# A change to a kernel

A Trainium2 kernel in raw Bass. Each change is traced through the code before it is run; then its result is given, and at the end why.

## The inputs

From the reference program:

~~~python
D_MODEL = 1024
BATCH = 1
SEQ = 512
DEPTH = 2
GRID_W = 64
CTX_LEN = 256
N_MIXERS = 2
N_ATTN_LAYERS = (DEPTH + N_MIXERS - 1) // N_MIXERS
N_RET_LAYERS = DEPTH // N_MIXERS
HEAD_DIM = 64
N_HEADS = D_MODEL // HEAD_DIM
N_KV_HEADS = N_HEADS // 4
GQA_GROUP = N_HEADS // N_KV_HEADS
WINDOW = 128
ATTN_BLOCK = 128
ATTN_PROJ = (N_HEADS + 2 * N_KV_HEADS) * HEAD_DIM
RET_HEADS = D_MODEL // 256
RET_QK_DIM = D_MODEL // RET_HEADS
RET_V_DIM = 2 * D_MODEL // RET_HEADS
RET_VWIDTH = 2 * D_MODEL
RET_CHUNK = 128
RET_PROJ = 2 * D_MODEL + 2 * RET_VWIDTH
D_FF = -(-8 * D_MODEL // (3 * 256)) * 256
ROPE_BASE = 10000.0
EPS = 1e-6
NEG_INF = -1e30
N_GROUPS = 4
GROUP_W = D_MODEL // N_GROUPS
HEADS = 4
HEAD_DIM_2 = GROUP_W // HEADS
CHUNK = 128
DIFF_QK = HEAD_DIM_2 // 2
ROT_HALF = DIFF_QK // 2
ROPE_THETA = 10000.0
Q_BLOCK = 128
D_FF_2 = 2816
G_AU, G_AV, G_BX, G_BB, G_BC, G_CF, G_DQ, G_DK, G_DV = range(9)
IN_COLS = 9 * GROUP_W
KV_COL0 = G_DK * GROUP_W
def setup_inputs(seed=0):
    out = dict(first_inputs(seed))
    for name, value in second_inputs(seed + 1).items():
        if name != "x":
            out[name + "_2"] = value
    return out
def setup_inputs(seed=0):
    import zlib
    import numpy as np
    out = dict(_drawn_inputs(seed))
    spreads = {}
    factors = {'norm1_g': 6.986,
     'norm2_g': 5.839,
     'attn_q_norm': 8.0,
     'attn_k_norm': 8.0,
     'attn_sink': 8.0,
     'ret_gn_g': 8.0,
     'norm1_g_2': 5.331,
     'norm2_g_2': 26.606,
     'gmlp_bs_2': 64.0,
     'lambda_q1_2': 41.89,
     'lambda_k1_2': 5.937,
     'lambda_q2_2': 119.643,
     'lambda_k2_2': 8.0,
     'subln_g_2': 200.0,
     'final_g_2': 23.787,
     'gmlp_ws_2': 2.704}
    for name, (base, spread) in spreads.items():
        noise = np.random.default_rng([zlib.crc32(name.encode()), seed]).standard_normal(out[name].shape)
        drawn = base * np.exp(spread * noise) if base else spread * noise
        out[name] = jnp.asarray(drawn.astype(out[name].dtype))
    for name, factor in factors.items():
        out[name] = (out[name] * factor).astype(out[name].dtype)
    return out
~~~

## The kernel

This version passes the check below. Parts that the changes do not touch are left out, as marked.

~~~python
from contextlib import ExitStack
import concourse.bass as bass
from concourse import mybir
import numpy as np
ALU = mybir.AluOpType
ACT = mybir.ActivationFunctionType
F32 = mybir.dt.float32
F32R = mybir.dt.float32r
BF16 = mybir.dt.bfloat16
AX = mybir.AxisListType.X
P = 128
D = 1024
KT = D // P
S = 512
L = 256
T = S + L
# ... lines 17 to 21 left out
NA = 6 * D // 512
A0 = 4
# ... lines 24 to 26 left out
ALL = ((0, S, 0), (S, T, 1))
# ... lines 28 to 40 left out
    def up(self, name, event, by=1):
        h = self.handle(name)
        self.n[name] += by
        self.values[name, event] = self.n[name]
        return h, by
# ... lines 46 to 48 left out
def plan_units():
    units, first = [], {}
    def add(key, tensor, indices, n):
        first[key] = len(units)
        units.extend((tensor, i, n) for i in indices)
# ... lines 54 to 67 left out
class Memory:
# ... lines 69 to 72 left out
        self.HH = t("HH", [P, KT, T], F32R)
        self.HL = t("HL", [P, KT, T], F32R)
# ... lines 75 to 89 left out
        self.PS = [ctx.enter_context(nc.psum_tensor(f"PS{b}", [P, 1024], F32)) for b in range(4)]
# ... lines 91 to 124 left out
        self.RI = t("RI", [P, T])
    def attention(self):
        t = self.tile
# ... lines 128 to 133 stand in the diff
        self.aRI = t("aRI", [P, T])
        self.aT2 = t("aT2", [P, S])
        self.aKF = t("aKF", [P, T])
        self.aCOS = t("aCOS", [P, S])
        self.aSIN = t("aSIN", [P, S])
        self.aBD = t("aBD", [P, P])
# ... lines 140 to 146 stand in the diff
        self.aMK = t("aMK", [P, 5 * P])
        self.aSK = t("aSK", [P, 16])
        self.aNM = t("aNM", [P, 16])
# ... lines 150 to 199 left out
def bank(ps, m):
    return ps[m // 2][:, 512 * (m % 2):512 * (m % 2) + 512]
def flat(t, a, b):
# ... lines 203 to 208 stand in the diff
    if b > 3:
        return [0, 1]
    return [1 + b] * (b > 0) + [2 + b, 0, 1] + [3 + b] * (b < 3)
def runs(tiles):
    out = []
    for at, k in enumerate(tiles):
        if out and out[-1][2] == 1 and k == out[-1][1] + 1:
            out[-1] = (out[-1][0], out[-1][1], 2)
        else:
            out.append((at, k, 1))
# ... lines 219 to 221 left out
def ada_slots():
    at, v = {}, 0
    for ch in range(CH):
        for j in range(FC):
            at["up", ch, j] = (v, v + 1)
            v += 2
        if ch == 0:
            for m in range(NV - 2 * FT):
                at["down", ch, m] = (v,)
                v += 1
    return at
def tensor_program(PE, M, on, FIRST):
    PS, HH, HL, WH, WL = M.PS, M.HH, M.HL, M.WH, M.WL
    def product(u, dst, src, nk, segs, after=None, ready=None):
        PE.wait_ge(*on("w_lo", u))
        if after:
            PE.wait_ge(*on(*after))
        hi, lo = src
        for k in range(nk):
            if ready:
                PE.wait_ge(*on(ready[0], (*ready[1:], k)))
            for i, (w, h) in enumerate(((WH, hi), (WH, lo), (WL, hi))):
                for a, b, _ in segs:
                    mm = PE.matmul(dst[:, a:b], w[u % 2][:, k * P:(k + 1) * P], h[:, k, a:b],
                                   start=(k == 0 and i == 0), stop=(k == nk - 1 and i == 2))
        mm.then_inc(*on.up("product", u))
    def product_pair(u, dst, segs, ready):
        for v in range(2):
            PE.wait_ge(*on("w_lo", u + v))
        for k in range(KT):
            PE.wait_ge(*on(ready[0], (*ready[1:], k)))
            for v in range(2):
                for i, (w, h) in enumerate(((WH, HH), (WH, HL), (WL, HH))):
                    for a, b, _ in segs:
                        mm = PE.matmul(dst[v][:, a:b], w[(u + v) % 2][:, k * P:(k + 1) * P], h[:, k, a:b],
# ... lines 257 to 263 stand in the diff
            if ready and m == tiles[0]:
# ... lines 265 to 271 stand in the diff
            PE.wait_ge(*on(f"ada_load{half}", (l, nb)))
            if half == 0 and before is not None:
                PE.wait_ge(*on("ada_copied", before))
            for q in range(4):
                mm = PE.matmul(M.acc[32 * q:32 * q + 32, :], M.CAC[:, l // 2, 4 * half + q, :], buf[half][:, q, :],
                               start=(half == 0), stop=(half == 1))
            mm.then_inc(*on.up("ada_sum", (l, nb, half)))
    def ada_turn(l, nb, ev):
# ... lines 280 to 283 left out
        mm.then_inc(*on.up("ada_turned", (l, nb)))
    def before_part(l, nb):
        return (l, nb - 1) if nb else (l - 1, NA - 1) if l else None
    def mean_square(tag, segs, summed):
        if summed:
            for i, t in enumerate((M.WK[2], M.WK[1])):
# ... lines 290 to 308 left out
    def feed_forward(l):
        segs = segments(l)
        gate = "gate_taken" if l < 2 else "gate_taken_conv"
        for ch in range(CH):
            up, down = FIRST["up", l, ch], FIRST["down", l, ch]
            for j in range(FC):
# ... lines 315 to 324 left out
                product(up + 2 * j, PS[0], (HH, HL), KT, segs, free[0])
                product(up + 2 * j + 1, PS[1], (HH, HL), KT, segs, free[1])
            for m in range(KT):
                after = (None, ("up_taken", (l, (ch + 1) * FC - 1)), (gate, (l, (ch + 1) * FC - 1)))[m] if m < 3 else \
                    ("x_down", (l, ch, m - 2))
                product(down + m, PS[m % 2 if m else 2], (M.DH, M.DL), FC, segs, after, ("d_lo", l, ch) if m == 0 else None)
# ... lines 331 to 356 stand in the diff
                b, n = i // 16, i % 16
                kh, ps = M.aK[:, 2 * (n // 8) + n % 2, :, :], PS[n % 2]
                if n == 0:
# ... lines 360 to 362 left out
                for at, k, count in runs(keys(b)):
                    for f in range(2):
                        mm = PE.matmul(ps[:, at * P:(at + count) * P], M.aQS[b % 2][:, n, :], kh[:, f, k * P:(k + count) * P],
                                       start=f == 0, stop=f == 1)
                mm.then_inc(*on.up("a_scores", i))
            i = step - LAG
            if 0 <= i < HEADS:
# ... lines 370 to 375 stand in the diff
                    mm = PE.transpose(PS[2][:, k * P:(k + 1) * P], M.aP[i % 4][:, k * P:(k + 1) * P], M.aID[:, :])
                mm.then_inc(*on.up("a_transposed", i))
            i = step - LAG - 2
            if i >= 0 and i % 2 == 0:
# ... lines 380 to 385 stand in the diff
                for k, kt in enumerate(tiles):
                    for g in range(2):
                        v0 = (2 * (t // 4) + g) * 64
                        mm = PE.matmul(out[64 * g:64 * g + 64, :], M.aV[:, kt, v0:v0 + 64], M.aPT[(i + g) % 4][:, k * P:(k + 1) * P],
                                       start=(k == 0), stop=(k == len(tiles) - 1))
                mm.then_inc(*on.up("a_values", i // 2))
    def retention():
        vb = [bank(PS, m) for m in range(6)]
        for h in range(4):
# ... lines 395 to 398 left out
            else:
                product(u, PS[0], (HH, HL), KT, IMG, after)
                product(u + 1, PS[1], (HH, HL), KT, IMG)
            product(u + 2, PS[2], (HH, HL), KT, ALL)
            product(u + 3, PS[3], (HH, HL), KT, ALL)
            for e in range(2):
                product(u + 4 + e, PS[e][:, 512:1024], (HH, HL), KT, IMG)
# ... lines 406 to 439 left out
            PE.wait_ge(*on("rms", ("r", h)))
            PE.wait_ge(*on("r_gate", (h, 3)))
            for n in range(4):
                half = n % 2
# ... lines 444 to 455 left out
    def mixers(l):
# ... lines 457 to 468 left out
        PE.wait_ge(*on("table", f"mixers{l}"))
# ... lines 470 to 509 left out
        for b in range(3 if n > S else 2):
            nm, k0 = (6, 0) if b < 2 else (2, S)
# ... lines 512 to 546 left out
        last = 2 if n > S else 1
        for t in range(2):
            PE.wait_ge(*on("o_squared", (l, t)))
            PE.wait_ge(*on("d_out", (l, last, 1)))
            PE.wait_ge(*on("d_turned", (l, last, 7)))
# ... lines 552 to 574 left out
def scalar_program(AC, M, on, FIRST, UNITS):
    PS, X, HH, MOD = M.PS, M.X, M.HH, M.MOD
    COPY, SQUARE, IDENT, EXP = ACT.Copy, ACT.Square, ACT.Identity, ACT.Exp
    def refill(u):
        if u >= len(UNITS):
            return
        n = UNITS[u][2]
        AC.wait_ge(*on(f"load{u % 2}", u))
        if u > 1:
            AC.wait_ge(*on("product", u - 2))
        AC.activation(M.WH[u % 2][:, 0:n], M.WR[u % 2][:, 0:n], COPY).then_inc(*on.up("w_hi", u))
    def ada_copy(l, nb, ev):
        AC.wait_ge(*on("ada_sum", (l, nb, 1)))
        if nb:
            AC.wait_ge(*on("ada_turned", (l, nb - 1)))
        AC.activation(ev, M.acc, COPY).then_inc(*on.up("ada_copied", (l, nb)))
    def rsqrt(tag, dst, var, tmp, ready):
        AC.wait_ge(*on(*ready))
        AC.activation(dst, var, ACT.Abs_reciprocal_sqrt, bias=M.EPSC[:, 0:1]).then_inc(*on.up("rsqrt", tag))
        AC.wait_ge(*on("rsqrt", tag))
        AC.activation(tmp, dst, SQUARE, scale=0.5 ** 0.5).then_inc(*on.up("rsqrt_half", tag))
# ... lines 596 to 627 left out
    def feed_forward(l, ada, tag):
# ... lines 629 to 631 left out
        if ada is not None:
            AC.wait_ge(*on("cb_load", ada))
            AC.activation(M.CB[:, :, :], M.CB[:, :, :], ACT.Silu).then_inc(*on.up("cb", ada))
        for ch in range(CH):
            up, down = FIRST["up", l, ch], FIRST["down", l, ch]
            for j in range(FC):
# ... lines 638 to 644 left out
                else:
                    AC.activation(SG[:, 0:n], PS[0][:, 0:n], COPY, scale=M.CW[:, l - 2, jj, 1:2]).then_inc(*on.up("conv_mid", (l, jj)))
# ... lines 647 to 650 left out
                AC.activation(M.DH[:, j, 0:n], HF[:, 0:n], COPY).then_inc(*on.up("d_hi", (l, jj)))
            for m in range(KT):
                refill(down + m + 2)
                if ch == CH - 1 and tag:
                    AC.wait_ge(*on("x_down", (l, ch, m)))
                    if tag == "2a" and m == 0:
                        AC.wait_ge(*on("x_load", 1))
                    if m > 1:
                        AC.wait_ge(*on("square_summed", (tag, m - 2)))
# ... lines 660 to 679 stand in the diff
            AC.activation(dst, raw[:, S:T], COPY).then_inc(*on.up("rope_ctx", n))
            if n < 8:
                continue
            AC.wait_ge(*on("rope", n))
            AC.wait_ge(*on("rope_ctx", n))
            for g in range(2):
                own, other = slice(64 * g, 64 * g + 64), slice(64 - 64 * g, 128 - 64 * g)
                kg = M.aK[:, 2 * half + g, :, :]
# ... lines 688 to 709 stand in the diff
                w = len(keys(b)) * P
                AC.wait_ge(*on("a_max", i))
                AC.wait_ge(*on("a_sink", i))
# ... lines 713 to 716 left out
            i = step - LAG - 3
            if i >= 0 and i % 2 == 0:
                b, t = i // 16, i % 16 // 2
                if t % 4 == 3:
# ... lines 721 to 733 stand in the diff
            u = FIRST["ret"] + 16 * h
            for i in range(4):
                refill(u + 2 + i)
            AC.wait_ge(*on("product", u + 3))
            for a in range(2):
                AC.activation(M.rK[:, a, S:T], PS[2 + a][:, S:T], COPY).then_inc(*on.up("rK_ctx", (h, a)))
# ... lines 740 to 751 left out
            for m in (0, 2, 4):
                AC.activation(M.rV[:, m, :], vb[m], COPY).then_inc(*on.up("rV", (h, m)))
            for e in range(4):
                d = PS[2 - e // 2][:, 512 * (e % 2):512 * (e % 2) + 512]
                AC.wait_ge(*on("r_values", (h, e)))
                AC.activation(M.rO[:, e, :], d, COPY).then_inc(*on.up("r_copied", (h, e)))
# ... lines 758 to 767 left out
            for e in range(4):
                AC.wait_ge(*on("y", (h, e)))
                AC.activation(M.rYH[:, e, :], M.rO[:, e, :], COPY).then_inc(*on.up("y_hi", (h, e)))
# ... lines 771 to 778 left out
    def mixers(l):
# ... lines 780 to 786 left out
        for m in range(nt):
            AC.activation(M.AV[:, m, :], bank(PS, m)[:, 0:L], ACT.Gelu_apprx_tanh).then_inc(*on.up("av_gelu", (l, m)))
        AC.wait_ge(*on("lambda_dots", l))
        AC.activation(M.LAM[:, 0:2], M.LAM[:, 0:2], EXP).then_inc(*on.up("lambda_exp", l))
        for i in range(12):
            refill(u + 4 + i)
            AC.wait_ge(*on("product", u + 2 + i))
            AC.activation(Z[:, i, 0:n], PS[i % 2][:, 0:n], COPY).then_inc(*on.up("z_copied", (l, i)))
        refill(u + 16)
        AC.wait_ge(*on("product", u + 14))
        AC.activation(M.DK[:, 0, :], PS[0][:, 0:T], COPY).then_inc(*on.up("z_copied", (l, 12)))
# ... lines 798 to 800 left out
        for q, t in enumerate((T1, T2)):
            mm = nt // 2
            AC.activation(t[:, 0:mm * L], flat(M.AV, q * mm, (q + 1) * mm), SQUARE).then_inc(*on.up("av_squared", (l, q)))
# ... lines 804 to 806 left out
        AC.activation(M.DK[:, 1, :], PS[1][:, 0:T], COPY).then_inc(*on.up("z_copied", (l, 13)))
        for v in range(2):
            refill(u + 18 + v)
            AC.wait_ge(*on("conv_product", (l, v)))
            AC.activation(T2[:, 0:n], T1[:, 0:n], COPY, scale=M.SW[:, v, 1:2]).then_inc(*on.up("sconv_mid", (l, v)))
        AC.wait_ge(*on("product", u + 17))
        for m in range(6):
            AC.activation(M.DV[:, m, :], bank(PS, m)[:, 0:L], COPY).then_inc(*on.up("dv_copied", (l, m)))
        def features(ms):
            for i, m in enumerate(ms):
                AC.wait_ge(*on("dft_features", (l, m)))
                AC.activation(M.Y[:, i, :, :], PS[i % 2][:, :].rearrange("p (t d) -> p t d", t=2)[:, :, 0:2 * P],
                              COPY).then_inc(*on.up("dft_copied", (l, m)))
        features(range(4))
        AC.wait_ge(*on("sconv", (l, 1)))
        for t, zt in ((0, 0), (1, 1), (2, 4), (3, 5)):
            AC.activation(HH[:, t, 0:n], Z[:, zt, 0:n], COPY).then_inc(*on.up("mix_hi", (l, t)))
        for t in range(2):
            AC.wait_ge(*on("dft_tokens", (l, 0, t)))
            AC.activation(HH[:, 4 + t, 0:S], PS[2 + t][:, 0:S], COPY).then_inc(*on.up("mix_hi", (l, 4 + t, 0) if n > S else (l, 4 + t)))
        if n > S:
            features((4, 5))
            for t in range(2):
                AC.wait_ge(*on("dft_tokens", (l, S, t)))
                AC.activation(HH[:, 4 + t, S:T], PS[2 + t][:, S:T], COPY).then_inc(*on.up("mix_hi", (l, 4 + t)))
        for b in range(3 if n > S else 2):
            nm = 6 if b < 2 else 2
            w = nm * P
            for step in range(8 + 3):
# ... lines 836 to 846 left out
                if 0 <= i < 8:
# ... lines 848 to 850 left out
                    AC.activation(M.dPT[i % 2][:, 0:nm, :], PS[2][:, 0:w].rearrange("p (a b) -> p a b", b=P),
                                  COPY).then_inc(*on.up("d_turned", (l, b, i)))
                i = step - 3
                if 0 <= i < 8 and i % 4 == 3:
# ... lines 855 to 857 left out
                    AC.activation(M.OD[:, :, a:a + P], PS[3][:, 512 * q:512 * q + 2 * P].rearrange("p (t q) -> p t q", t=2),
                                  COPY).then_inc(*on.up("d_out", (l, b, q)))
        last = 2 if n > S else 1
        N = [*M.dP[0], M.dP[1][0]]
        AC.wait_ge(*on("d_out", (l, last, 1)))
        for t in range(2):
            AC.activation(N[t][:, 0:n], M.OD[:, t, 0:n], SQUARE).then_inc(*on.up("o_squared", (l, t)))
        for t in range(2):
            rsqrt(("o", l, t), N[2 + t][:, 0:n], PS[2 + t][:, 0:n], N[t][:, 0:n], ("o_square_sum", (l, t)))
            AC.wait_ge(*on("o_scaled", (l, t)))
            AC.activation(HH[:, 6 + t, 0:n], M.OD[:, t, 0:n], COPY).then_inc(*on.up("mix_hi", (l, 6 + t)))
# ... lines 869 to 872 left out
    AC.activation(M.LT[0], M.LT[1], EXP, scale=-1.0).then_inc(*on.up("decay_exp", 0))
# ... lines 874 to 877 left out
    AC.wait_ge(*on("ada_turned", (0, A0 - 1)))
# ... lines 879 to 900 left out
def vector_program(VE, M, on, FIRST, UNITS):
    PS, X, HH, HL, MOD, SCL = M.PS, M.X, M.HH, M.HL, M.MOD, M.SCL
    def refill(u):
        if u >= len(UNITS):
            return
        n = UNITS[u][2]
        VE.wait_ge(*on("w_hi", u))
        VE.tensor_tensor(M.WL[u % 2][:, 0:n], M.WR[u % 2][:, 0:n], M.WH[u % 2][:, 0:n].bitcast(F32),
                         ALU.subtract).then_inc(*on.up("w_lo", u))
# ... lines 910 to 912 left out
    def ada_finish(l, part, v0, v1):
        VE.wait_ge(*on("ada_turned", (l, v1 // 4 - 1)))
# ... lines 915 to 920 left out
        for which in range(2):
# ... lines 922 to 942 left out
    def newton(tag, dst, var, tmp):
        VE.wait_ge(*on("rsqrt_half", tag))
        step(VE.scalar_tensor_tensor(tmp, var, EPS, tmp, ALU.add, ALU.mult), ("newton", tag))
        VE.scalar_tensor_tensor(dst, tmp, 1.5, dst, ALU.subtract, ALU.mult, reverse0=True).then_inc(*on.up("rms", tag))
        VE.wait_ge(*on("rms", tag))
# ... lines 948 to 983 left out
    def feed_forward(l, ada):
# ... lines 985 to 988 left out
        if ada is not None:
            VE.wait_ge(*on("cb", ada))
        for ch in range(CH):
            up, down = FIRST["up", l, ch], FIRST["down", l, ch]
            for j in range(FC):
# ... lines 994 to 1005 left out
                    ada_tiles(ada, slots["up", ch, j][:1])
# ... lines 1007 to 1015 left out
                if ada is not None:
                    ada_tiles(ada, slots["up", ch, j][1:])
            for m in range(KT):
# ... lines 1019 to 1024 left out
                if ada is not None:
                    ada_tiles(ada, slots.get(("down", ch, m), ()))
                if ada is not None and ch == CH - 1 and m == 0:
                    ada_bias(ada)
    def attention():
# ... lines 1030 to 1038 stand in the diff
            VE.wait_ge(*on("q_normed", n))
# ... lines 1040 to 1047 stand in the diff
            VE.tensor_tensor(dst, T1, M.aT2[:, :], ALU.add).then_inc(*on.up("rope", n))
            if n == 7:
                ada_finish(0, 2, 4 * A0, NV)
            if n < 8:
                continue
            VE.wait_ge(*on("rope", n))
            for g in range(2):
                own, other = slice(64 * g, 64 * g + 64), slice(64 - 64 * g, 128 - 64 * g)
                kg = M.aK[:, 2 * half + g, :, :]
                for i, (a, b) in enumerate(((0, L), (L, T))):
                    hi = kg[own, 0, a:b].bitcast(F32)
# ... lines 1059 to 1084 stand in the diff
                w = len(keys(b)) * P
                VE.wait_ge(*on("a_scores", i))
                m0 = P if b == 0 or b > 3 else 0
                if i > 3:
                    VE.wait_ge(*on("a_transposed", i - 4))
                VE.tensor_tensor_reduce(M.aP[i % 4][:, 0:w], PS[n % 2][:, 0:w], M.aMK[:, m0:m0 + w], -0.125,
                                        M.aSK[:, n:n + 1], ALU.add, ALU.min, M.aNM[:, n:n + 1]).then_inc(*on.up("a_max", i))
            i = at - 1
            if 0 <= i < HEADS:
                b, n = i // 16, i % 16
                w = len(keys(b)) * P
                VE.wait_ge(*on("a_exp", i))
                step(VE.reciprocal(M.aRSM[:, n:n + 1], M.aRSM[:, n:n + 1]), ("a_sum", i))
                VE.tensor_scalar(M.aP[i % 4][:, 0:w], M.aP[i % 4][:, 0:w], M.aRSM[:, n:n + 1], None,
# ... lines 1099 to 1105 stand in the diff
                    o = slice(t - 3, t + 1)
                    VE.wait_ge(*on("o_hi", (b, t // 4)))
                    VE.tensor_tensor(HL[:, o, b * P:(b + 1) * P], bank(PS, 6 + t // 4).rearrange("p (a b) -> p a b", b=P),
                                     HH[:, o, b * P:(b + 1) * P].bitcast(F32), ALU.subtract).then_inc(*on.up("o_lo", (b, t // 4)))
    def retention():
        vb = [bank(PS, m) for m in range(6)]
        T1, T2, DC, TMP, DS = M.rAT[:, 0, :], M.rAT[:, 1, :], M.rDC[:, :], M.rTMP, M.rDS
        VE.wait_ge(*on("table", "retention"))
        VE.memset(M.rON[:, :], 1.0 / 512).then_inc(*on.up("step", "rON"))
        def rope(h, what, pa, pb, dst):
# ... lines 1116 to 1118 left out
            step(VE.tensor_tensor(dst[:, 0, 0:S], T1, T2, ALU.subtract), ("r3", e))
            step(VE.tensor_tensor(T1, pa[:, 0:S], M.rSIN[:, :], ALU.mult), ("r4", e))
            step(VE.tensor_tensor(T2, pb[:, 0:S], M.rCOS[:, :], ALU.mult), ("r5", e))
            VE.tensor_tensor(dst[:, 1, 0:S], T1, T2, ALU.add).then_inc(*on.up("r_rope", e))
        for h in range(4):
# ... lines 1124 to 1177 left out
            for n in range(4):
                half = n % 2
# ... lines 1180 to 1186 left out
    def mixers(l):
# ... lines 1188 to 1194 left out
        VE.wait_ge(*on("table", f"mixers{l}"))
# ... lines 1196 to 1199 left out
        VE.tensor_scalar(LAM[:, 2:3], LAM[:, 2:3], lam0, -1.0, ALU.add, ALU.mult).then_inc(*on.up("step", ("lambda", l, 2)))
        VE.tensor_scalar(M.SLG[:, :], M.SLG[:, :], 1.0 - lam0, None, ALU.mult).then_inc(*on.up("step", ("subln", l)))
# ... lines 1202 to 1247 left out
        def low(k, a, b, src, event):
            VE.wait_ge(*on("mix_hi", event))
            VE.tensor_tensor(HL[:, k, a:b], src, HH[:, k, a:b].bitcast(F32), ALU.subtract).then_inc(*on.up("mix_lo", event))
# ... lines 1251 to 1323 left out
    for l in (2, 3):
# ... lines 1325 to 1328 left out
        if l == 2:
            norm("3a", 3, 0, ALL)
# ... lines 1331 to 1334 left out
def pool_program(PO, M, on, dram):
    X, WK = M.X, M.WK
    def squares(tag, n):
        PO.memset(WK[2][:, 0:n], 0.0).then_inc(*on.up("square_summed", (tag, -1)))
        for k in range(KT - 1):
            PO.wait_ge(*on("squared", (tag, k)))
            PO.wait_ge(*on("square_summed", (tag, k - 1)))
            PO.tensor_tensor(WK[2][:, 0:n], WK[2][:, 0:n], WK[k % 2][:, 0:n], ALU.add).then_inc(*on.up("square_summed", (tag, k)))
    def modulation(l):
        PO.dma_start(flat(M.CB, 0, 2), dram["cb"][min(l // 2, 1)]).then_inc(*on.up("cb_load", l, 16))
        for v in range(NV):
            if v > 2:
                PO.wait_ge(*on("ada_taken", (l, v - 3)))
# ... lines 1348 to 1356 stand in the diff
            if i > 3:
                PO.wait_ge(*on("a_transposed", i - 4))
            PO.tensor_copy(M.aP[i % 4][:, w:w + 1], M.aSK[:, n:n + 1]).then_inc(*on.up("a_sink", i))
    def retention():
        for h in range(4):
            for e in range(4):
                PO.wait_ge(*on("r_squared", (h, e)))
                PO.wait_ge(*on("r_gate", (h, e)))
                PO.tensor_tensor(M.rO[:, e, :], M.rO[:, e, :], M.rG[:, e, :], ALU.mult).then_inc(*on.up("r_gated", (h, e)))
    def mixers(l):
        RT = M.mRT
        PO.wait_ge(*on("table", f"mixers{l}"))
        for t in range(4):
            q = M.Z[:, 10 + t, 0:S] if t < 2 else M.DK[:, t - 2, 0:S]
            PO.wait_ge(*on("rope_swapped", (l, t)))
            PO.tensor_tensor(q, q, M.mCOS[:, :], ALU.mult)
            PO.tensor_tensor(RT[:, :], RT[:, :], M.mSIN[:, :], ALU.mult).then_inc(*on.up("rope_sin", (l, t)))
            PO.wait_ge(*on("rope_sin", (l, t)))
            PO.tensor_tensor(q, q, RT[:, :], ALU.add).then_inc(*on.up("roped", (l, t)))
    attention()
    PO.wait_ge(*on("o_lo", (5, 1)))
    squares("0b", T)
    modulation(1)
    PO.wait_ge(*on("d_lo", (0, 1, FC - 1)))
    squares("1a", T)
    retention()
    PO.wait_ge(*on("r_decayed", (3, 5)))
    squares("1b", S)
    modulation(2)
    PO.wait_ge(*on("d_lo", (1, 1, FC - 1)))
    squares("2a", T)
    for l in (2, 3):
        segs = segments(l)
        mixers(l)
        PO.wait_ge(*on("mix_lo", (l, 7)))
# ... lines 1392 to 1394 left out
        PO.wait_ge(*on("d_lo", (l, 1, FC - 1)))
        squares("3a" if l == 2 else "final", segs[-1][1])
def sync_program(SP, M, on, FIRST, UNITS, dram, out):
    def load(u):
# ... lines 1399 to 1401 left out
        if u > 1:
            SP.wait_ge(*on("w_lo", u - 2))
        SP.dma_start(M.WR[u % 2][:, 0:n], dram[tensor][i]).then_inc(*on.up(f"load{u % 2}", u, 16))
    def ada(l, nb, half, buf, after=None):
        if after is not None:
            SP.wait_ge(*on("ada_sum", (*after, half)))
        SP.dma_start(buf[half], dram["ada"][(nb + l * NA) * 2 + half]).then_inc(*on.up(f"ada_load{half}", (l, nb), 16))
    def table(name, loads):
        for t, src in loads:
            SP.dma_start(t, src).then_inc(*on.up("table", name, 16))
# ... lines 1412 to 1419 left out
    SP.dma_start(M.CW[:, :, :, :], dram["ffnconv"]).then_inc(*on.up("small", 0, 16))
    for t, name in ((M.CIN, "cin"), (M.ADB, "adb"), (M.GN, "gn"), (M.SEL, "sel"), (M.LG, "decay"), (M.FG, "finalg")):
        ap = t[:, :] if len(t.shape) == 2 else t[:].rearrange(
            {3: "p a b -> p (a b)", 4: "p a b c -> p (a b c)"}[len(t.shape)])
        SP.dma_start(ap, dram[name]).then_inc(*on.up("small", 0, 16))
    buf = [t[:, :, :] for t in M.AR0]
    for half in range(2):
        ada(0, 0, half, buf)
    SP.dma_start(M.X[:, :, :], dram["xt"].rearrange("p (k t) -> p k t", k=KT)).then_inc(*on.up("x_load", 0, 16))
    for nb in range(1, A0):
        for half in range(2):
            ada(0, nb, half, buf, (0, nb - 1))
    load(0)
    load(1)
    table("attention", ((M.aCOS[:, :], dram["cos64"]), (M.aSIN[:, :], dram["sin64"]), (M.aBD[:, :], dram["bd64"]),
                        (M.aQG[:, :], dram["qkgain"])))
# ... lines 1436 to 1448 stand in the diff
    SP.dma_start(M.aID[:, :], dram["ident"]).then_inc(*on.up("aID", 0, 16))
    u = FIRST["out", 0]
    for n in range(KT):
        load(u + n + 2)
    SP.wait_ge(*on("o_lo", (5, 1)))
    feed_forward(0)
    SP.wait_ge(*on("h_lo", ("1a", KT - 1)))
    SP.dma_start(M.X[:, :, S:T], dram["xc2"].rearrange("p (k t) -> p k t", k=KT)).then_inc(*on.up("x_load", 1, 16))
    table("retention", ((M.rCOS[:, :], dram["cos256"]), (M.rSIN[:, :], dram["sin256"]), (M.rGG[:, :], dram["gngain"])))
    u = FIRST["ret"]
    for h in range(4):
        if h:
            SP.wait_ge(*on("r_out", (h - 1, 3)))
        SP.dma_start(M.rDS, dram["dist"]).then_inc(*on.up("r_dist_load", h, 16))
        for n in range(16):
            load(u + 16 * h + n + 2)
    SP.wait_ge(*on("r_out", (3, 3)))
    feed_forward(1)
    for l in (2, 3):
        SP.wait_ge(*on("h_lo", (f"{l}a", KT - 1)))
        table(f"mixers{l}", ((M.dBD[:, :], dram["bd64"]), (M.SLG[:, :], dram["subln"][l - 2]), (M.LQ[:, :, :], dram["lambda"][l - 2]),
# ... lines 1470 to 1472 left out
        SP.dma_start(M.CN[:, :, :, :], dram["dft512"]).then_inc(*on.up("dft", (l, 0), 16))
# ... lines 1474 to 1476 left out
        if l == 2:
            SP.wait_ge(*on("dft_tokens", (l, 0, 1)))
            SP.dma_start(M.CN[:, :, 0, :], dram["dft256"]).then_inc(*on.up("dft", (l, 1), 16))
# ... lines 1480 to 1482 left out
        if l == 2:
            SP.wait_ge(*on("mix_lo", (l, 7)))
        feed_forward(l)
    for k in range(KT):
        SP.wait_ge(*on("final", k))
        SP.dma_start(out[k], M.X[:, k, 0:S]).then_inc(*on.up("stored", k, 16))
    SP.wait_ge(*on("stored", KT - 1))
def rotary(dim, feature):
    f = np.float32
    half = dim // 4
# ... lines 1493 to 1498 left out
def layout(x):
# ... lines 1500 to 1509 left out
    adb = np.concatenate([a["ada_b"], a["b_ada_2"]], 0)
    d["adb"] = adb.reshape(4, NV, P).transpose(2, 0, 1).reshape(P, -1)
    g = np.stack([np.concatenate([a["norm1_g"], a["norm1_g_2"]], 0), np.concatenate([a["norm2_g"], a["norm2_g_2"]], 0)], 1)
# ... lines 1513 to 1518 left out
    w = np.concatenate([a["ada_w"], a["w_ada_2"]], 0)
    d["ada"] = w[0].reshape(2, 4, P, 12, 512).transpose(3, 0, 2, 1, 4).reshape(24, P, 4, 512)
# ... lines 1521 to 1523 left out
    def units(w, kt):
        n = w.shape[1] // P
        return w.reshape(kt, P, n, P).transpose(2, 1, 0, 3).reshape(n, P, kt * P)
    w = a["attn_w_qkv"][0]
# ... lines 1528 to 1534 stand in the diff
    d["bd64"] = np.kron(np.eye(2, dtype=f), np.full((64, 64), 1 / 64, f))
    d["ident"] = np.eye(P, dtype=f)
    d["cos64"], d["sin64"] = rotary(64, np.arange(P) % 64)
    r, n = np.arange(P)[:, None], np.arange(3 * P)[None, :]
    mask = []
    for b in range(4):
        key = b * P - P + n
        mask.append(np.where((n >= r) & (n - r <= 2 * P) & (key >= 0) & (key < S), 0.0, -1e31))
    d["mask"] = np.stack(mask, 1).reshape(P, -1).astype(f)
    w, wo = a["ret_w_qkvg"][0], a["ret_w_o"][0]
    pair = np.concatenate([np.arange(64), np.arange(128, 192), np.arange(64, 128), np.arange(192, 256)])
    parts = []
    for h in range(4):
        parts.append(units(w[:, 256 * h + pair], KT))
        parts.append(units(w[:, D + 256 * h + pair], KT))
        parts.append(units(w[:, 4 * D + 512 * h:4 * D + 512 * h + 256], KT))
        parts.append(w[:, 2 * D + 512 * h:2 * D + 512 * (h + 1)].reshape(4, 2, P, 512).transpose(0, 2, 1, 3).reshape(4, P, UNIT))
        parts.append(units(w[:, 4 * D + 512 * h + 256:4 * D + 512 * (h + 1)], KT))
        u = wo[512 * h:512 * (h + 1)].reshape(4, P, 4, 2, P).transpose(2, 1, 3, 0, 4)
        parts.append(u.reshape(4, P, UNIT))
    wi = units(a["ffn_w_in"][1], KT)
# ... lines 1556 to 1594 left out
def program(shapes, nc_of):
    values = {}
    for final in (False, True):
# ... lines 1598 to 1600 left out
        units, first = plan_units()
# ... lines 1602 to 1619 left out
~~~

## The check

Each version is built for the chip and then run in the instruction-level simulator with its race detector on. The run must end, and the outputs must be finite and agree with the reference within bounds. A version can fail by a data race, a semaphore race, a deadlock, NaN or inf, wrong values, a read of memory that it has not written, or a refusal by the build. The simulator fills memory that was never written with NaN and refuses most reads of bytes that still belong to an earlier tile.

## Change 1, to the kernel above

~~~diff
--- before.py
+++ after.py
@@ -128,6 +128,7 @@
         self.aQ = t("aQ", [P, 8, T])
         self.aK = t("aK", [P, 4, 2, T], F32R)
         self.aV = t("aV", [P, 8, L])
+        QS0 = t("aQS0", [P, 16, P], F32R)
         top = self.top
         self.aRAW = [t(f"aR{i}", [P, T]) for i in range(2)]
         self.aSQ = t("aSQ", [P, T])
@@ -140,7 +141,7 @@
         self.aQG = t("aQG", [P, 2])
         self.aAR = t("aAR", [P, 4, 512])
         self.top = top
-        self.aQS = [t(f"aQS{i}", [P, 16, P], F32R) for i in range(2)]
+        self.aQS = [QS0, t("aQS1", [P, 16, P], F32R)]
         self.aP = [t(f"aP{i}", [P, NB]) for i in range(4)]
         self.aPT = [t(f"aPT{i}", [P, 5 * P]) for i in range(4)]
         self.aID = t("aID", [P, P])
@@ -203,6 +204,10 @@
     return t[:, a:b, :].rearrange("p a b -> p (a b)")
 def segments(l):
     return ALL if l in (0, 2) else IMG
+QK = (8, 9, 0, 1, 2, 3, 4, 5, 6, 7)
+V_PLACES = (0, 6, 7)
+def v_place(ps, m):
+    return bank(ps, V_PLACES[m // 2])[:, L * (m % 2):L * (m % 2) + L]
 HEADS = 6 * 16
 LAG = 3
 def keys(b):
@@ -257,7 +262,7 @@
                                        start=(k == 0 and i == 0), stop=(k == KT - 1 and i == 2))
                 if k == KT - 1:
                     mm.then_inc(*on.up("product", u + v))
-    def product_rows(u, nk, k0, width, tiles, dst, first, last, ready=None):
+    def product_rows(u, nk, k0, width, tiles, dst, first, last, ready=None, paired=None):
         PE.wait_ge(*on("w_lo", u))
         for at in range(nk * len(tiles)):
             k, m = (at // len(tiles), tiles[at % len(tiles)]) if ready else (at % nk, tiles[at // nk])
@@ -265,7 +270,10 @@
                 PE.wait_ge(*on(ready[0], (*ready[1:], k0 + k)))
             for i, (h, w) in enumerate(((HH, WH), (HH, WL), (HL, WH))):
                 mm = PE.matmul(dst(m), h[:, k0 + k, m * P:(m + 1) * P], w[u % 2][:, k * width:(k + 1) * width],
-                               start=(first and k == 0 and i == 0), stop=(last and k == nk - 1 and i == 2))
+                               start=(first and k == 0 and i == 0 and not (paired and m % 2)),
+                               stop=(last and k == nk - 1 and i == 2 and not (paired and m % 2 == 0)))
+            if paired and last and k == nk - 1 and m % 2 and m != tiles[-1]:
+                mm.then_inc(*on.up(paired, m // 2))
         mm.then_inc(*on.up("product", u))
     def ada_sum(l, nb, buf, before):
         for half in range(2):
@@ -331,26 +339,24 @@
     def attention():
         u = FIRST["qkv"]
         buf = (flat(M.aV, 0, 8).rearrange("p (a n) -> p a n", a=4), M.aAR)
-        for n in range(10):
-            half = n % 2
-            if n == 0:
+        for p, n in enumerate(QK):
+            if p == 0:
                 product_pair(u, PS, ALL, ("h_lo", "0a"))
-            if n > 1:
-                product(u + n, PS[half], (HH, HL), KT, ALL, ("q_squared", n - 2))
+            if p > 1:
+                product(u + p, PS[p % 2], (HH, HL), KT, ALL, ("q_squared", QK[p - 2]))
             if n < 8:
                 ada_sum(0, A0 + n, buf, (0, A0 + n - 1))
             PE.wait_ge(*on("q_squared", n))
-            PE.wait_ge(*on("table", "attention") if n == 0 else on("rms", ("q", n - 1)))
+            PE.wait_ge(*on("rms", ("q", QK[p - 1])) if p else on("table", "attention"))
             for a, b, _ in ALL:
                 mm = PE.matmul(PS[2][:, a:b], M.aBD[:, :], M.aSQ[:, a:b], start=True, stop=True)
             mm.then_inc(*on.up("q_square_sum", n))
             if n < 8:
                 ada_turn(0, A0 + n, M.aKF)
-        PE.wait_ge(*on("rms", ("q", 9)))
+        PE.wait_ge(*on("step", ("mod", 0, 2)))
         for half in range(2):
-            product_rows(u + 10 + half, 4, 4 * half, L, range(6), lambda m: bank(PS, m)[:, 0:L], half == 0, half == 1)
-        PE.wait_ge(*on("aV_odd", 5))
-        PE.wait_ge(*on("aV", 4))
+            product_rows(u + 10 + half, 4, 4 * half, L, range(6), lambda m: v_place(PS, m), half == 0, half == 1, None, "v_rows")
+        PE.wait_ge(*on("aV", 0))
         for step in range(HEADS + LAG + 2):
             i = step
             if i < HEADS:
@@ -370,6 +376,7 @@
                 PE.wait_ge(*on("a_prob", i))
                 if i == 0:
                     PE.wait_ge(*on("aID", 0))
+                    PE.wait_ge(*on("rms", ("q", QK[-1])))
                 if i > 0:
                     PE.wait_ge(*on("a_turned", i - 1))
                 for k in range(len(keys(i // 16))):
@@ -380,6 +387,8 @@
                 b, t = i // 16, i % 16 // 2
                 out = bank(PS, 6 + t // 4)[:, t % 4 * P:(t % 4 + 1) * P]
                 PE.wait_ge(*on("a_turned", i + 1))
+                if i == 0:
+                    PE.wait_ge(*on("aV", 2))
                 if t % 4 == 0 and b:
                     PE.wait_ge(*on("o_lo", (b - 1, t // 4)))
                 tiles = keys(b)
@@ -660,20 +669,21 @@
                     square(tag, m, ns)
     def attention():
         u = FIRST["qkv"]
-        for n in range(10):
-            half, raw = n % 2, M.aRAW[n % 2]
-            AC.wait_ge(*on("product", u + n))
-            if n:
-                AC.wait_ge(*on("rope", n - 1))
+        for p, n in enumerate(QK):
+            half, raw = p % 2, M.aRAW[p % 2]
+            AC.wait_ge(*on("product", u + p))
+            if p:
+                AC.wait_ge(*on("rope", QK[p - 1]))
             AC.activation(raw[:, :], PS[half][:, 0:T], COPY).then_inc(*on.up("q_raw", n))
             AC.activation(M.aSQ[:, :], PS[half][:, 0:T], SQUARE).then_inc(*on.up("q_squared", n))
-            refill(u + n + 2)
+            refill(u + p + 2)
             if n < 8:
+                if n == 0:
+                    AC.wait_ge(*on("k_lo", (1, 1, 1)))
+                    AC.wait_ge(*on("k_hi2", (1, 1, 1)))
                 ada_copy(0, A0 + n, M.aKF[:, 0:512])
             rsqrt(("q", n), M.aRI[:, :], PS[2][:, 0:T], M.aSQ[:, :], ("q_square_sum", n))
             AC.wait_ge(*on("q_normed", n))
-            if n == 8:
-                AC.wait_ge(*on("ada_turned", (0, NA - 1)))
             if n == 9:
                 AC.wait_ge(*on("k_lo", (0, 1, 1)))
             dst = M.aQ[:, n, S:T] if n < 8 else M.aKF[:, 0:L]
@@ -688,22 +698,29 @@
                 for i, (a, b) in enumerate(((0, L), (L, T))):
                     AC.activation(kg[own, 0, a:b], M.aKF[own, a:b], COPY).then_inc(*on.up("k_hi", (half, g, i)))
                     AC.activation(kg[other, 1, a:b], M.aKF[own, a:b], COPY).then_inc(*on.up("k_hi2", (half, g, i)))
-        for v in range(2):
-            refill(u + 12 + v)
-        AC.wait_ge(*on("product", u + 11))
-        for m in (0, 2, 4):
-            AC.activation(M.aV[:, m + 2 if m < 4 else m - 4, :], bank(PS, m)[:, 0:L], COPY).then_inc(*on.up("aV", m))
         def stack(b, g):
             own = slice(64 * g, 64 * g + 64)
             dst = M.aQS[b % 2][:].rearrange("p (t g) n -> p g t n", g=2)
             if b > 1:
                 AC.wait_ge(*on("a_scores", 16 * b - 17))
             AC.activation(dst[own, g], M.aQ[own, :, b * P:(b + 1) * P], COPY).then_inc(*on.up("q_hi", (b, g)))
-        AC.wait_ge(*on("aV_odd", 5))
-        AC.wait_ge(*on("q_t1", 9))
+        AC.wait_ge(*on("rope", QK[-1]))
         for g in range(2):
             stack(0, g)
+        for v in range(2):
+            refill(u + 12 + v)
+        for i in range(3):
+            AC.wait_ge(*(on("v_rows", i) if i < 2 else on("product", u + 11)))
+            a = (2, 4, 0)[i]
+            AC.activation(flat(M.aV, a, a + 2), bank(PS, V_PLACES[i]), COPY).then_inc(*on.up("aV", i))
         for step in range(HEADS + LAG + 4):
+            i = step - LAG
+            if 0 <= i < HEADS:
+                w = len(keys(i // 16)) * P
+                AC.wait_ge(*on("a_transposed", i))
+                if i > 3:
+                    AC.wait_ge(*on("a_values", (i - 4) // 2))
+                AC.activation(M.aPT[i % 4][:, 0:w], PS[2][:, 0:w], COPY).then_inc(*on.up("a_turned", i))
             i = step
             if i < HEADS:
                 b, n = i // 16, i % 16
@@ -721,13 +738,6 @@
                     AC.wait_ge(*on("a_values", i // 2))
                     AC.activation(HH[:, t - 3:t + 1, b * P:(b + 1) * P], bank(PS, 6 + t // 4).rearrange(
                         "p (a b) -> p a b", b=P), COPY).then_inc(*on.up("o_hi", (b, t // 4)))
-            i = step - LAG
-            if 0 <= i < HEADS:
-                w = len(keys(i // 16)) * P
-                AC.wait_ge(*on("a_transposed", i))
-                if i > 3:
-                    AC.wait_ge(*on("a_values", (i - 4) // 2))
-                AC.activation(M.aPT[i % 4][:, 0:w], PS[2][:, 0:w], COPY).then_inc(*on.up("a_turned", i))
     def retention():
         vb = [bank(PS, m) for m in range(6)]
         for h in range(4):
@@ -1030,9 +1040,9 @@
         u = FIRST["qkv"]
         VE.wait_ge(*on("table", "attention"))
         T1 = M.aSQ[:, 0:S]
-        for n in range(10):
-            half, raw, gain = n % 2, M.aRAW[n % 2], M.aQG[:, n // 8:n // 8 + 1]
-            refill(u + n + 2)
+        for p, n in enumerate(QK):
+            half, raw, gain = p % 2, M.aRAW[p % 2], M.aQG[:, n // 8:n // 8 + 1]
+            refill(u + p + 2)
             newton(("q", n), M.aRI[:, :], PS[2][:, 0:T], M.aSQ[:, :])
             VE.wait_ge(*on("q_raw", n))
             VE.scalar_tensor_tensor(raw[:, :], raw[:, :], gain, M.aRI[:, :], ALU.mult, ALU.mult).then_inc(*on.up("q_normed", n))
@@ -1040,8 +1050,6 @@
             step(VE.stream_shuffle(M.aT2[:, :], raw[:, 0:S], list(range(16, 32)) + list(range(16))), ("q_swapped", n))
             step(VE.tensor_tensor(M.aT2[:, :], M.aT2[:, :], M.aSIN[:, :], ALU.mult), ("q_sin", n))
             VE.wait_ge(*on("q_t1", n))
-            if n == 8:
-                VE.wait_ge(*on("ada_turned", (0, NA - 1)))
             if n == 9:
                 VE.wait_ge(*on("k_hi2", (0, 1, 1)))
             dst = M.aQ[:, n, 0:S] if n < 8 else M.aKF[:, L:T]
@@ -1059,26 +1067,23 @@
                     VE.wait_ge(*on("k_hi", (half, g, i)))
                     VE.tensor_tensor(kg[own, 1, a:b], M.aKF[own, a:b], hi, ALU.subtract)
                     VE.tensor_tensor(kg[other, 0, a:b], M.aKF[own, a:b], hi, ALU.subtract).then_inc(*on.up("k_lo", (half, g, i)))
-        for v in range(2):
-            refill(u + 12 + v)
-        VE.wait_ge(*on("product", u + 11))
-        for m in (1, 3, 5):
-            VE.tensor_copy(M.aV[:, m + 2 if m < 4 else m - 4, :], bank(PS, m)[:, 0:L]).then_inc(*on.up("aV_odd", m))
-        VE.wait_ge(*on("aV", 4))
-        VE.wait_ge(*on("q_t1", 9))
-        VE.memset(M.aMK[:, P:4 * P], 0.0)
-        VE.wait_ge(*on("mask", 0))
-        VE.tensor_scalar(M.aSK[:, :], M.aSK[:, :], -1.0, None, ALU.mult).then_inc(*on.up("aSK", 0))
-        VE.wait_ge(*on("aSK", 0))
         def stack(b, g):
             own, other = slice(64 * g, 64 * g + 64), slice(64 - 64 * g, 128 - 64 * g)
             dst = M.aQS[b % 2][:].rearrange("p (t g) n -> p g t n", g=2)
             VE.wait_ge(*on("q_hi", (b, g)))
             VE.tensor_tensor(dst[other, g], M.aQ[own, :, b * P:(b + 1) * P], dst[own, g].bitcast(F32),
                              ALU.subtract).then_inc(*on.up("q_stacked", (b, g)))
+        VE.wait_ge(*on("rope", QK[-1]))
         for g in range(2):
             stack(0, g)
-        for at in range(HEADS + LAG + 4):
+        for v in range(2):
+            refill(u + 12 + v)
+        VE.wait_ge(*on("rope_ctx", QK[-1]))
+        VE.memset(M.aMK[:, P:4 * P], 0.0)
+        VE.wait_ge(*on("mask", 0))
+        VE.tensor_scalar(M.aSK[:, :], M.aSK[:, :], -1.0, None, ALU.mult).then_inc(*on.up("aSK", 0))
+        VE.wait_ge(*on("aSK", 0))
+        for at in range(HEADS + LAG + 5):
             i = at
             if i < HEADS:
                 b, n = i // 16, i % 16
@@ -1099,7 +1104,7 @@
                                  ALU.mult).then_inc(*on.up("a_prob", i))
                 if n in (4, 9) and b < 5:
                     stack(b + 1, n // 9)
-            i = at - LAG - 3
+            i = at - LAG - 4
             if i >= 0 and i % 2 == 0:
                 b, t = i // 16, i % 16 // 2
                 if t % 4 == 3:
@@ -1348,9 +1353,9 @@
             PO.dma_start(M.AT[v % 3][:, :], dram["adat"][l - 1, v]).then_inc(*on.up(f"mod_load{v % 3}", (l, v), 16))
     def attention():
         PO.wait_ge(*on("table", "attention"))
-        for n in range(10):
+        for p, n in enumerate(QK):
             PO.wait_ge(*on("q_normed", n))
-            PO.tensor_tensor(M.aSQ[:, 0:S], M.aRAW[n % 2][:, 0:S], M.aCOS[:, :], ALU.mult).then_inc(*on.up("q_t1", n))
+            PO.tensor_tensor(M.aSQ[:, 0:S], M.aRAW[p % 2][:, 0:S], M.aCOS[:, :], ALU.mult).then_inc(*on.up("q_t1", n))
         PO.wait_ge(*on("aSK", 0))
         for i in range(HEADS):
             w, n = len(keys(i // 16)) * P, i % 16
@@ -1436,13 +1441,14 @@
     u = FIRST["qkv"]
     buf = (M.aV[:, :, :].rearrange("p (a b) n -> p a (b n)", b=2), M.aAR[:, :, :])
     for n in range(12):
-        if n < 8:
+        part = {0: 0}.get(n, n - 2 if 2 < n < 10 else None)
+        if part is not None:
             for half in range(2):
-                ada(0, A0 + n, half, buf, (0, A0 + n - 1))
+                ada(0, A0 + part, half, buf, (0, A0 + part - 1))
         load(u + n + 2)
-    SP.wait_ge(*on("aV_odd", 5))
-    SP.wait_ge(*on("aV", 4))
-    SP.wait_ge(*on("q_t1", 9))
+    SP.wait_ge(*on("rope", QK[-1]))
+    SP.wait_ge(*on("rope_ctx", QK[-1]))
+    SP.wait_ge(*on("ada_sum", (0, NA - 1, 1)))
     for t, src in ((M.aSK[:, :], dram["sink"]), (M.aMK[:, 0:P], dram["mask"][:, 3 * P:4 * P]),
                    (M.aMK[:, 4 * P:5 * P], dram["mask"][:, 5 * P:6 * P])):
         SP.dma_start(t, src).then_inc(*on.up("mask", 0, 16))
@@ -1528,7 +1534,7 @@
     heads = [h for p in range(2) for j in range(4) for h in ((2 * p) * 4 + j, (2 * p + 1) * 4 + j)]
     order = np.concatenate([np.arange(h * 64, h * 64 + 64) for h in heads])
     wv = w[:, 1280:].reshape(2, 4, P, L).transpose(0, 2, 1, 3).reshape(2, P, UNIT)
-    d["wqkv"] = np.concatenate([units(w[:, order], KT), units(w[:, 1024:1280], KT), wv], 0)
+    d["wqkv"] = np.concatenate([units(w[:, 1024:1280], KT), units(w[:, order], KT), wv], 0)
     d["wo0"] = units(a["attn_w_o"][0][order], KT)
     d["sink"] = np.broadcast_to(a["attn_sink"][0][heads].reshape(1, 16), (P, 16))
     d["qkgain"] = np.stack([np.tile(a["attn_q_norm"][0], 2), np.tile(a["attn_k_norm"][0], 2)], 1)
~~~

### Trace

1. Hunks in order.
 - Memory: `QS0` moves below `top`; `aQS1` takes the first slot of the overlay.
 - `QK`, `V_PLACES` and `v_place`: K units first, V rows packed two per bank in banks 0, 6, 7.
 - `product_rows`: `paired` alters start/stop and increments `v_rows`.
 - PE: order `QK`; new waits on `("mod",0,2)`, `aV` 0, `rms` at i=0, `aV` 2.
 - AC: order, `aKF` guards, `stack(0)` before V, three wide `aV` copies, `a_turned` block moved ahead of the exp.
 - VE: order, odd V copies removed, mask set-up later, `o_lo` one trip later.
 - PO: order.
 - SP: ada parts re-timed, three waits replaced.
 - Host: K columns lead `wqkv`.

2. Space and overlay. Before, in bytes per partition from `top`: R0, R1, SQ, RI take 12288, T2 ends at 14336, KF 17408, COS 19456, SIN 21504, BD 22016, QG 22048 (its slot padded to 32), AR 30240. The second layout has two aQS at 16384, then aP, aPT, aID, aMK and small tiles. It is the longer one, and 8192 of it moves below `top`, so its end is unchanged. The first layout now ends near 38432, still below that end by printed sizes (NB is unseen, about 641). No growth follows. The temporaries do shift by 8192; whether an early live buffer lies under `aCOS` or `aAR` depends on lines left out.

3. New aliases, with NB near 641: aQS1 0–8192 over R0, R1 and SQ's front; aP0 to 10756 over SQ's tail and RI; aP1, aP2, aP3 to 18560 over RI, T2, KF, COS; aPT from 18560 over COS, SIN, BD, QG, AR; aID and aMK over AR's tail. Is each last reader ordered?
 - VE writes aP after `rope` 7, which follows `q_t1` 7 (PO's COS and RAW reads) and its own reads. PE's `ada_turn` read of KF is covered because `ada_finish` at n=7 waits `ada_turned`.
 - PO's write to aP waits `aSK`, set by VE after that.
 - SP's mask DMA hits AR's tail; `SP.wait_ge(*on("ada_sum", (0, NA - 1, 1)))` covers PE's read.
 - VE's memset of aMK also meets AR, covered by `ada_finish`.
 - AC's writes to aPT follow `a_transposed`, later than every PE read of BD and AR.
 - aQS1 is written by AC in later steps, after `rope` 7; the `rope_ctx` read of RAW is AC's own earlier instruction.

4. K first: p=0 gives n=8, half 0; p=1 gives n=9, half 1, so `kg = M.aK[:, 2 * half + g]` indexes 0–3 as before. Host units 0,1 are columns 1024:1280, units 2–9 the queries: they match `product(u + p)`. Gain uses `n // 8`. For p=2 PE waits `q_squared` 8, and AC issued `q_raw` 8 before it on a FIFO engine.

5. aKF. Does `ada_copy` at n=0 overwrite K still being split? `AC.wait_ge(*on("k_lo", (1, 1, 1)))` closes VE's reads, and `k_hi2` closes AC's own. The deleted n==8 waits guarded ada data that now comes later, so nothing is lost. Later copies wait `ada_turned` of nb-1. No cycle: VE's n=9 trip needs only AC's n=9 trip.

6. SP by hand, u taken as the first unit. n=0: ada part 0, load u+2. n=1,2: loads u+3, u+4. n=3: part 1 waits `ada_sum` (0,4), which PE makes at p=2 using unit u+2, already loaded. Middle n=6: part 4 waits `ada_sum` (0,7) from p=5, unit u+5 loaded at n=3. Last n=9: part 7 waits p=8, unit u+8 loaded at n=6. n=10, 11 load u+12 and u+13 behind `w_lo` u+10 and u+11, which VE makes at p=8 and 9. Each part is on its way before PE's trip needs it; no deadlock.

7. V in PSUM. Order is m outer, k inner. Unit u+10: m=0 starts at k=0, clearing the bank's bits and writing columns 0:256; m=1 has no start, so columns 256:512 have clear bits and overwrite. The Trainium skill's PSUM page gives exactly this idiom: first_mm on the first matmul in the bank, with later groups in disjoint columns. Unit u+11 has first False, so both halves add. Only odd m carries stop; that page says last_mm has no effect. Output is 256 columns inside one bank.

8. `v_rows` increments at m=1 and m=3 of unit u+11; m=5 gives `product`. AC copies bank 0 to aV 2,3, bank 6 to 4,5, bank 7 to 0,1. The old map m+2 / m-4 gives the same. [P,512] into `flat(M.aV, a, a + 2)` fits.

9. Are banks 0, 6, 7 free? Bank 0 was last read for p=8, before `q_squared` 7, which PE waited. The skill says ScalarE is strict FIFO. Banks 6 and 7 plausibly hold `acc` and the turned data (their definitions are left out). PE waits `("mod", 0, 2)`, named by `ada_finish(0, 2, ...)`; the line making that event, and whether it follows the last PSUM read, is left out. `acc` is read by `ada_copy`, before `ada_turned`, which VE waited.
 Scores at i=0 write bank 0 after `aV` 0; at i=1 bank 2, after q_squared 7. Transposes into PS[2] wait `rms` 7. Values in banks 6,7 wait `aV` 2, and AC's order makes `aV` 1 earlier. No two engines share a bank unordered.

10. aV's old role as ada buffer: AC writes it after `v_rows`, which PE issues after all `ada_sum`. aK for scores: VE's mod step follows `k_lo`; `k_hi2` is AC's, earlier than `aV` 0. Closed.

11. stack(0). AC and VE wait `rope` 7 for columns 0:128; VE's read of its own rope output gets the semaphore too. Columns S:T for b=4,5 come from AC; VE waits `rope_ctx` 7, and AC inherits that through `a_max`. aQS0 aliases no temporary now, so the missing `q_t1` wait is harmless.

12. Steady loop. AC at step s: `a_turned` (s-3), then exp(s). PE step s does scores(s), then transposes (s-3), which need `a_prob` (s-3), hence exp(s-3) from AC's step s-3. Nothing needs exp(s) first. s=3: turned(0) needs transposed(0), needing prob(0) on VE trip 1. Block change: `o_lo` (b-1,1) is at VE trip 16b+5, its `o_hi` at AC step 16b+4, its values at PE step 16b+3; PE's reuse is at step 16b+13. For `o_lo` (b-1,0) it is trip 16b-3 against step 16b+5. Last: i=94 on VE is at=101, below 104; AC's i=94 is step 100, below 103.

13. Refills 12 and 13 after stack(0): AC waits `product` u+10 and u+11; PE's V needs only `mod`, already past on VE. VE then waits `w_hi`. No cycle. `v_rows` replaces `aV_odd`, so the name count is level.

14. Weighing: no printed line gives a fault. The riskiest new access is V into banks 6 and 7, closed by `PE.wait_ge(*on("step", ("mod", 0, 2)))` together with the `aV` 2 wait; the residue is the unseen event and the shifted early loads. The forecast is a pass.

Verdict before the run: it passes the check (chance of passing: 77 in 100).

### Result

The version passed the check. It also gave the right result on a Trainium2 chip.

## Why change 1 passed

A near version failed with a data race:

~~~text
RaceCondition: Single-core race (core 0)
WRITE(aKF_82) without proper synchronization with prior op READ(aKF_82) which is Activation instruction #69, but this WRITE is only synchronized with Activation instructions through #68.
Prior Instruction I-18662 : ACT Activation out=[dt.float32r@aK_74_set+5632:[[6144, 64], [1, 512]]] in=[dt.float32@aKF_82_set+49408:[[768, 64], [1, 512]], 0, 1, 0] func=ActivationFunctionType.Copy  update:S[k_hi2]++1
Current Instruction I-18673 : ACT Activation wait:S[ada_turned]>=4 out=[dt.float32@aKF_82_set:[[768, 128], [1, 512]]] in=[dt.float32@PS3_set:[[1024, 128], [1, 512]], 0, 1, 0] func=ActivationFunctionType.Copy  update:S[ada_copied]++1
~~~

From that version to this one:

~~~diff
--- before.py
+++ after.py
@@ -681,4 +681,5 @@
                 if n == 0:
                     AC.wait_ge(*on("k_lo", (1, 1, 1)))
+                    AC.wait_ge(*on("k_hi2", (1, 1, 1)))
                 ada_copy(0, A0 + n, M.aKF[:, 0:512])
             rsqrt(("q", n), M.aRI[:, :], PS[2][:, 0:T], M.aSQ[:, :], ("q_square_sum", n))
~~~

The change runs the two K units first. The query trips that follow reuse `M.aKF[:, 0:512]` as the `ada_copy` target while K may still be being split out of `aKF`. In the old order K came last, so no `ada_copy` followed the split.

Two engines read the last K piece. VE's `k_lo` waits on `k_hi`, so AC's `AC.wait_ge(*on("k_lo", (1, 1, 1)))` covers VE's reads and AC up to `k_hi`. AC issues the `k_hi2` copy after `k_hi`, and `k_lo` does not cover it.

The near version omitted `AC.wait_ge(*on("k_hi2", (1, 1, 1)))`. Its message names exactly this pair. The read at `aKF_82_set+49408` with step 768 is partition 64, column 256, and its output offset 5632 is K index 3, f=1, column 256: `k_hi2` for half 1, g 1, i 1, AC instruction #69. The write is `ada_copy` into 512 columns, synchronized only through #68.

The deciding rule behind the message: on ScalarE a write must be synchronized, by a wait or an explicit drain, with a prior read of the same bytes, even on the same engine. A skill page calls ScalarE strict FIFO, and the checker does not count that as enough. Whether the near version goes wrong on a chip is not run.

The trace in hindsight. Step 5 decided it: it asked about `ada_copy` over K and closed the AC side with `k_hi2`, the line the near version lacks.

Step 5 says "VE's n=9 trip needs only AC's n=9 trip"; that trip also waits for PO's `q_t1` 9 and for `k_hi2` (0, 1, 1) from AC's n=8 trip. Step 13 says "PE's V needs only `mod`"; `product_rows` also waits `w_lo` for u+10 and u+11, made on VE at p=8 and 9. Neither adds a cycle.

Step 3 closes the `rope_ctx` read of RAW before AC's write of aQS1 by AC's own order alone, which by the message's rule is not enough. Either of VE's waits, on `q_hi` (0, 1) or on `rope_ctx` 7, closes it, since AC inherits them through `a_max`.

Step 9 rested on left-out lines for `acc` and the mod event; the message shows `ada_copied` reading `PS3_set`, and the pass settles the ordering in the checker. Step 2 left the early loads open, and the pass settles those there too.

To carry over. When a reorder makes a scratch buffer get rewritten after reads that used to come last, check that the rewrite's waits cover every reader, including reads on the same engine issued after the one another wait happens to cover.
